# A change to a kernel

A Trainium2 kernel in raw Bass. Each change is traced through the code before it is run; then its result is given, and at the end why.

## The inputs

From the reference program:

~~~python
D_MODEL = 1024
BATCH = 1
SEQ = 256
DEPTH = 2
N_A_LAYERS = DEPTH // 2
N_B_LAYERS = DEPTH - N_A_LAYERS
POOL_WINDOWS = (2, 4, 8, 16)
N_POOL_GROUPS = len(POOL_WINDOWS)
POOL_GROUP = D_MODEL // N_POOL_GROUPS
HEAD_DIM = 64
N_HEADS = D_MODEL // HEAD_DIM
MOBA_BLOCK = 256
MOBA_TOPK = 3
Q_BLOCK = 128
NUM_BUCKETS = 32
MAX_DISTANCE = 128
D_FF = -(-8 * D_MODEL // (3 * 256)) * 256
EPS = 1e-6
DEPTH_2 = 1
F32 = jnp.float32
RMS_EPS = 1e-6
N_ATTN_HEADS = 8
ATTN_HEAD_DIM = 64
ATTN_W = N_ATTN_HEADS * ATTN_HEAD_DIM
IDX_HEADS = 16
IDX_DIM = 32
IDX_Q = IDX_HEADS * IDX_DIM
TOPK_MAX = 256
Q_BLOCK_2 = 64
N_BUCKETS = 32
RWKV_HEADS = 8
RWKV_HEAD = 64
RWKV_W = RWKV_HEADS * RWKV_HEAD
DECAY_LORA = 64
ICLR_LORA = 64
GATE_LORA = 128
RWKV_IN = 3 * RWKV_W + DECAY_LORA + ICLR_LORA + GATE_LORA
GN_EPS = 64e-5
RWKV_START = 3 * ATTN_W + IDX_Q + IDX_DIM + IDX_HEADS
N_IN = RWKV_START + RWKV_IN + 2 * D_MODEL
N_EXPERTS = 64
N_GROUPS = 8
TOPK_GROUPS = 4
MOE_TOPK = 8
def setup_inputs(seed=0):
    out = dict(first_inputs(seed))
    for name, value in second_inputs(seed + 1).items():
        if name != "x":
            out[name + "_2"] = value
    return out
def setup_inputs(seed=0):
    import zlib
    import numpy as np
    out = dict(_drawn_inputs(seed))
    spreads = {}
    factors = {'norm1_g_2': 2.681,
     'k_k_2': 47.576,
     'k_a_2': 4.667,
     'lnx_g_2': 30.829,
     'lnx_b_2': 23.595,
     'final_g_2': 7.565,
     'norm2_g_2': 4.289}
    for name, (base, spread) in spreads.items():
        noise = np.random.default_rng([zlib.crc32(name.encode()), seed]).standard_normal(out[name].shape)
        drawn = base * np.exp(spread * noise) if base else spread * noise
        out[name] = jnp.asarray(drawn.astype(out[name].dtype))
    for name, factor in factors.items():
        out[name] = (out[name] * factor).astype(out[name].dtype)
    return out
~~~

## The kernel

This version passes the check below. Parts that the changes do not touch are left out, as marked.

~~~python
import math
from contextlib import ExitStack
import numpy as np
import concourse.bass as bass
from concourse import mybir
F32 = mybir.dt.float32
BF16 = mybir.dt.bfloat16
F32R = mybir.dt.float32r
I32 = mybir.dt.int32
ALU = mybir.AluOpType
ACT = mybir.ActivationFunctionType
AX_X = mybir.AxisListType.X
P = 128
T = 256
TB = T // P
D = 1024
KC = D // P
D_FF = 2816
FFN_CHUNKS = D_FF // P
# ... lines 20 to 29 left out
EXPERTS, GROUPS, TOP_GROUPS, MOE_TOPK, EXPERT_FF = 64, 8, 4, 8, 256
ROUTED_SCALE = 2.5
# ... lines 32 to 34 left out
TAKEN = -3e38
TILE = KC * P
SLOT = 3 * TILE
RING = 11
S_FFN1 = 0
S_KVQ = S_FFN1 + FFN_CHUNKS
S_ADA = S_KVQ + 8
S_O = S_ADA + 16
S_FFN2 = S_O + 3
# ... lines 44 to 54 left out
CAP = 64
PAIRS = EXPERTS // 2
QUADS = EXPERTS // 4
# ... lines 58 to 64 left out
VEC = {}
_n = 0
for _name, _w in VEC_PARTS:
    VEC[_name] = (_n, _n + _w)
    _n += _w
N_VEC = _n
# ... lines 71 to 87 left out
    two = lambda m: np.concatenate([m, m], 0)
# ... lines 89 to 115 left out
def build(nc, xT, vec, consts, selector, inv_count, pool_w, ws, rel, lora, router, router_bias, experts, out):
    bias_line = nc.dram_tensor("bias_line", (HEADS_1 + HEADS_2, SHIFTS, 2 * T), F32, kind="Internal").ap()
    dense_rows = nc.dram_tensor("dense_rows", (EXPERTS, T), F32, kind="Internal").ap()
    with ExitStack() as ctx:
        def sb(name, shape, dt=F32):
            return ctx.enter_context(nc.sbuf_tensor(name, shape, dt))
        def sem(name):
            return ctx.enter_context(nc.semaphore(name))
        ring_at = -(-nc.sbuf_base // 32) * 32
        ring = sb("ring", [P, RING * SLOT])
        scr_at = -(-nc.sbuf_base // 32) * 32
        scr = sb("scr", [P, 14600])
        x = sb("x", [P, KC, T])
        vecs = sb("vecs", [P, N_VEC])
        con = sb("con", [P, N_CONST])
        ones = sb("ones", [P, P])
        zeros = sb("zeros", [P, 512], BF16)
        rt = sb("rt", [P, T])
        rinv = sb("rinv", [P, T])
        small = sb("small", [P, 64])
        mod = sb("mod", [P, 48])
        scale1 = sb("scale1", [P, KC])
        scale2 = sb("scale2", [P, KC])
        relw = sb("relw", [BUCKETS + 1, HEADS_1 + HEADS_2])
        banks = ctx.enter_context(nc.psum_tensor("banks", [P, 8, 512], F32))
        B = [banks[:, i, :] for i in range(8)]
        def view(lo, *dims, base=scr):
            n = int(np.prod(dims))
            v = base[:, lo:lo + n]
            if len(dims) == 2:
                return v.rearrange("p (a b) -> p a b", a=dims[0])
            if len(dims) == 3:
                return v.rearrange("p (a b c) -> p a b c", a=dims[0], b=dims[1])
            return v
        def rounded(name, at, cols):
            return nc.alloc_sbuf_tensor_at(name, [P, cols], F32R, offset=at)[:]
        def slot(n):
            return ring[:, PLACE[n] * SLOT:(PLACE[n] + 1) * SLOT]
        def vcol(name, c):
            return vecs[:, VEC[name][0] + c:VEC[name][0] + c + 1]
# ... lines 156 to 158 left out
        headones = cst("headones")
        eps, gn_eps = small[:, 0:1], small[:, 1:2]
        h = view(0, KC, T)
        sq = view(2048, KC, T)
        hp, pw_b, pw_c = view(4352, KC, PAD + T), view(6528, KC, PAD + T), view(8704, KC, PAD + T)
# ... lines 164 to 170 stand in the diff
        act_lo = [rounded(f"act_lo{q}", scr_at + 4 * (4096 + T * q), T) for q in range(1)] + [rounded("act_lo1", scr_at + 4 * 5632, T)]
        slot_lo = [rounded(f"slot_lo{q}", ring_at + 4 * SLOT * q, SLOT) for q in range(RING)]
        hq = sq
        ex, pts = view(2048, 3, 384), view(3200, 2, 384)
        nmax, rsum, rrec = small[:, 2:8], small[:, 8:14], small[:, 14:20]
        q1, k1, v1, bias1 = view(4352, KC, T), view(6400, KC, T), view(8448, TB, D), view(10496, HEADS_1, T)
# ... lines 177 to 183 stand in the diff
        csil, csig = small[:, 20:28], small[:, 28:36]
        modrow = view(12032, 3, 512)
        line_sb, sel_sb = view(13952, 2 * T), view(0, 2 * T)
        q2, k2, v2, iqT = view(2048, AC, T), view(3072, AC, T), view(4096, TB, ATTN_W), view(5120, AC, T)
        ikr, iw = view(6144, T), view(6400, TB, IDX_HEADS)
        zr = view(6432, ZR, T + 1)
        sig_a, sig_r = view(10032, KC, T), view(12080, KC, T)
        o2, rw = view(0, AC, T), view(1024, AC, T)
        in_hi = slot_lo[4][:, 0:KC * T].rearrange("p (c t) -> p c t", c=KC)
        in_lo = kv_lo
        win_hi = [rounded(f"win_hi{q}", scr_at + 4 * (10032 + TILE * q), TILE) for q in range(4)]
        v2_cols = rounded("v2_hi", scr_at + 4 * 10032, 4 * TILE)
        v2_hi = v2_cols.rearrange("p (t c m) -> p t c m", t=4, c=KC)
        v2_lo_cols = rounded("v2_lo", ring_at + 4 * (SLOT * PLACE[S_WIN + 6] + 2 * TILE), 4 * TILE)
# ... lines 198 to 238 left out
        gathered_h = [view(7506 + 2048 * q, KC, 4 * CAP) for q in range(2)]
        pick = [rounded(f"pick{q}", scr_at + 4 * (11608 + 512 * q), TB * 4 * CAP).rearrange("p (a b) -> p a b", a=TB) for q in range(2)]
        spread = [rounded(f"spread{q}", scr_at + 4 * (13656 + T * q), T) for q in range(2)]
        ident_r = rounded("ident_r", scr_at + 4 * 14168, P)
        gate_hi, gate_lo = (rounded(n, scr_at + 4 * at, TB * EXPERTS).rearrange("p (a e) -> p a e", a=TB) for n, at in (("gate_hi", 14296), ("gate_lo", 14424)))
        slot_gate = [small[:, 56 + q:57 + q] for q in range(2)]
        sig_p, gated_p, act_p, act_pt = view(4352, T), view(4608, T), view(4864, T), view(5120, 2, P)
        out_hi = rounded("out_hi", scr_at + 4 * 5376, D)
        out_lo = rounded("out_lo", scr_at + 4 * 12632, D)
        sig_s, act_s = view(6432, T), view(6688, T)
        wb = view(5 * SLOT, UNITS, T, base=ring)
        weighted = view(9216, 2, T)
        landed = [sem(f"weights_landed{i}") for i in range(RING)]
        w_used = sem("weights_used")
        x_loaded, vec_loaded, const_loaded, sel_loaded, pool_loaded = (sem(s) for s in ("x_loaded", "vec_loaded", "const_loaded", "sel_loaded", "pool_loaded"))
# ... lines 254 to 260 stand in the diff
        csig_ready, csil_ready, mod_copied, mod_turned, mod_ready = (
            sem(s) for s in ("csig_ready", "csil_ready", "mod_copied", "mod_turned", "mod_ready"))
        out_ready, out_done = sem("out_ready"), sem("out_done")
        bias2_lora_loaded, router_loaded = sem("bias2_lora_loaded"), sem("router_loaded")
        idx_ready, relu_ready, relu_used = sem("idx_ready"), sem("relu_ready"), sem("relu_used")
        iw_turned, iw_ready = sem("iw_turned"), sem("iw_ready")
        shifted, lora_in, lora_out, decay_ready, iclr_ready = (
            sem(n) for n in ("shifted", "lora_in", "lora_out", "decay_ready", "iclr_ready"))
        kk_sq, kk_norm, bonus_in, bonus_used, head_sums_ready = (sem(n) for n in ("kk_sq", "kk_norm", "bonus_in", "bonus_used", "head_sums_ready"))
        tilde_ready, turned, turned_used = (sem(n) for n in ("tilde_ready", "turned", "turned_used"))
        pair_ready, pair_used, level_m, level_x, x_copied, level_d, inv_ready = (
            sem(n) for n in ("pair_ready", "pair_used", "level_m", "level_x", "x_copied", "level_d", "inv_ready"))
        rhs_ready, rhs_copied, u_ready, u_copied, g_ready, state_ready, y_ready, y_copied = (
            sem(n) for n in ("rhs_ready", "rhs_copied", "u_ready", "u_copied", "g_ready", "state_ready", "y_ready", "y_copied"))
        gn_sq, gn_rt, rw_ready = (sem(n) for n in ("gn_sq", "gn_rt", "rw_ready"))
        KK_SUM, BONUS_SUM, GN_SUM, GN_VAR = 1, 2, 3, 4
        br_ready, mixed_ready = sem("br_ready"), sem("mixed_ready")
        logits_ready, scores_ready, gates_ready, gates_turned, gates_copied, gates_stored = (
            sem(n) for n in ("logits_ready", "scores_ready", "gates_ready", "gates_turned", "gates_copied", "gates_stored"))
        shared_landed, shared_gated, tok_turned, tok_hi_ready, tok_lo_ready = (sem(n) for n in ("shared_landed", "shared_gated", "tok_turned", "tok_hi_ready", "tok_lo_ready"))
        mask_ready, rank_ready, beyond_ready, beyond_sum, flag_ready = (sem(n) for n in ("mask_ready", "rank_ready", "beyond_ready", "beyond_sum", "flag_ready"))
        gu_landed, down_landed = [sem(f"gu_landed{u}") for u in range(UNITS)], [sem(f"down_landed{u}") for u in range(UNITS)]
        pick_turned, spread_ready = sem("pick_turned"), sem("spread_ready")
        pick_ready, gather_ready, gather_copied = sem("pick_ready"), sem("gather_ready"), sem("gather_copied")
        pair_gu, pair_sig, pair_act, pair_turned, pair_act_t, pair_down, pair_hi, pair_lo, pair_spread = (
            sem(n) for n in ("pair_gu", "pair_sig", "pair_act", "pair_turned", "pair_act_t", "pair_down", "pair_hi", "pair_lo", "pair_spread"))
        unit_landed, wb_landed = [sem(f"unit_landed{u}") for u in range(UNITS)], [sem(f"wb_landed{u}") for u in range(UNITS)]
        unit_used, dense_gu, dense_sig, dense_step, dense_act = (sem(n) for n in ("unit_used", "dense_gu", "dense_sig", "dense_step", "dense_act"))
        h_hi_ready, h_lo_ready = sem("h_hi_ready"), sem("h_lo_ready")
        kvq_w_hi, kvq_w_lo, win_w_hi, win_w_lo = (sem(n) for n in ("kvq_weights_hi", "kvq_weights_lo", "win_weights_hi", "win_weights_lo"))
        gu_hi_ready, gu_lo_ready, down_hi_ready, down_lo_ready = (sem(n) for n in ("gu_hi_ready", "gu_lo_ready", "down_hi_ready", "down_lo_ready"))
        dve_step, act_step = sem("dve_step"), sem("act_step")
        block = ctx.enter_context(nc.Block())
        LHALF = NCH * AC // 2
        def level_bank(b0, half, col):
            return banks[:, b0 + 2 * half:b0 + 2 * half + 2, col:col + LHALF // 2 * CH].rearrange("p a (j t) -> p a j t", t=CH)
        def level_half(a, half):
            return a[:, half * LHALF:(half + 1) * LHALF, :].rearrange("p (j a) t -> p a j t", a=2)
        def four_heads(b0):
# ... lines 300 to 309 stand in the diff
        BR_GROUP = 48
        W_IW, W_IK, W_ZR, W_V, W_Q, W_GATE = 0, 5, 6, 20, 24, 32
        def win_hi_of(i):
            if W_V <= i < W_Q:
                return v2_cols[:, (i - W_V) * TILE:(i - W_V + 1) * TILE]
# ... lines 315 to 325 left out
        def load_toeplitz(eng, dst, first, heads, signal):
            for a in range(P // SHIFTS):
                start = first * SHIFTS * 2 * T + P - 1 - SHIFTS * a
                src = bass.AP(bias_line.tensor, start, [[2 * T - 1, SHIFTS], [SHIFTS * 2 * T, heads], [1, T]])
                eng.dma_start(dst[SHIFTS * a:SHIFTS * (a + 1)], src).then_inc(signal, 16)
        @block.sync
        def _(sp):
# ... lines 333 to 335 left out
            sp.dma_start(vecs[:], vec).then_inc(vec_loaded, 16)
# ... lines 337 to 340 left out
            for n in range(RING):
                if n == 2:
                    sp.wait_ge(line_copied, 1)
                    heads = HEADS_1 + HEADS_2
                    sp.dma_start(bias_line, line_sb[0:heads, :].unsqueeze(1).broadcast_to([heads, SHIFTS, 2 * T])).then_inc(line_stored, 16)
                    sp.dma_start(con[:], consts).then_inc(const_loaded, 16)
                load(n)
            with sp.Fori(1, S_TURNS // RING) as i:
                for s in range(RING):
                    sp.wait_ge(w_used, RING * i + (s + 1 - RING))
                    sp.dma_start(slot(s), ws[RING * i + s]).then_inc(landed[s], 16)
# ... lines 352 to 426 left out
        def _(pe):
            def wait_slot(n):
                pe.wait_ge(landed[PLACE[n]], 16 * LOADS[n])
            def norm_sum(k):
                for g in range(4):
                    pe.wait_ge(sq_ready, 4 * k + g + 1)
                    for c in (2 * g, 2 * g + 1):
                        mm = nc.tensor.matmul(B[6][:, 0:T], ones[:], sq[:, c, :], start=(c == 0), stop=(c == KC - 1))
                mm.then_inc(ss_ready, 1)
# ... lines 436 to 451 left out
            def ffn(base, k, done):
                clear_y()
                with pe.Fori(0, 2) as i:
                    for s in range(RING + 1):
                        if s < RING:
                            w, lo, bank = gu_hi[s % 2], slot_lo[PLACE[base + s]], B[4 + s % 2]
                            pe.wait_ge(gu_lo_ready, RING * i + (done + s + 1))
                            for half in range(2):
                                for c in range(KC):
                                    part = slice(half * TILE + c * P, half * TILE + (c + 1) * P)
                                    if s == 0 and half == 0:
                                        pe.wait_ge(h_lo_ready, H_PARTS[k] + c + 1)
                                    mm = three(bank[:, half * T:(half + 1) * T], w[:, part], lo[:, part], h_hi[:, c, :], h_lo[:, c, :], c == 0, c == KC - 1)
                            mm.then_inc(gu_ready, 1)
                        if s >= 1:
                            a = (s - 1) % 2
                            w, lo = down_hi[a], slot_lo[PLACE[base + s - 1]][:, 2 * TILE:]
                            pe.wait_ge(act_ready, RING * i + (done + s))
                            pe.wait_ge(down_lo_ready, RING * i + (done + s))
                            for c in range(KC):
                                part = slice(c * P, (c + 1) * P)
                                mm = three(B[c // 2][:, c % 2 * T:c % 2 * T + T], w[:, part], lo[:, part], act_hi[a], act_lo[a], False, False)
                            mm.then_inc(w_used, 1)
# ... lines 475 to 526 left out
            def proj_three(u, stationary, moving, ready=None, n=T):
# ... lines 528 to 530 left out
                for c in range(KC):
                    if ready is not None:
                        pe.wait_ge(h_lo_ready, ready + c + 1)
# ... lines 534 to 552 left out
            pe.wait_ge(csil_ready, 1)
            attention(HEADS_1, 0, q1, k1, v1, ex, pts, B[4:5], between=modulation)
            pe.wait_ge(o_copied, HEADS_1 // 2)
            for i in range(24, 32):
# ... lines 557 to 559 left out
                for c in range(KC):
                    mm = nc.tensor.matmul(B[dc // 2][:, dc % 2 * T:dc % 2 * T + T], w[:, c * P:(c + 1) * P], h[:, c, :], start=(c == 0), stop=(c == KC - 1))
                if dc % 2:
                    mm.then_inc(res_ready, 1)
            pe.wait_ge(res_ready, 4)
# ... lines 565 to 577 stand in the diff
            def head_sums(src, b0):
                for c in range(AC):
                    mm = nc.tensor.matmul(B[b0 + c // 2][:, c % 2 * T:c % 2 * T + T], headones, src[:, c, :], start=True, stop=True)
                return mm
            def low_rank(b0, lo, src, col):
                for c in range(AC):
                    mm = nc.tensor.matmul(B[b0 + c // 2][:, c % 2 * T:c % 2 * T + T], loraw[lo, col + c * P:col + (c + 1) * P], lo_t[lo, src, :], start=True, stop=True)
# ... lines 585 to 687 left out
            def products(b0, lhs, rhs, start, stop):
# ... lines 689 to 794 left out
            done = 2 * FFN_CHUNKS
# ... lines 796 to 800 left out
            def two_quads(i, n=None):
                first, last = n == 0, n == QUADS // 2 - 1
                shared_gu, shared_down = SHARED_GATE_UP.get(n, {}), SHARED_DOWN.get(n, {})
                for k in range(4):
# ... lines 805 to 818 left out
                    if more:
                        pe.wait_ge(pick_ready, 2 * i + (q + 2))
                        if k - 1 in shared_gu:
                            pe.wait_ge(act_ready, done + shared_gu[k - 1] + 1)
# ... lines 823 to 845 left out
                    if k in shared_down:
                        pe.wait_ge(act_ready, done + shared_down[k] + 1)
# ... lines 848 to 865 left out
                            mm = expert_down(unit((s - 1) // 2), (s - 1) % 2, act_f[:, (s - 1) % 2, :])
                            if s % 2 == 0:
                                mm.then_inc(unit_used, 1)
            norm_sum(7)
        @block.scalar
# ... lines 871 to 877 stand in the diff
                    if k == 0:
# ... lines 879 to 884 stand in the diff
                if k in (1, 3, 6):
                    load_table(ACT.Sigmoid)
# ... lines 887 to 907 stand in the diff
            def evacuate(u, dst, n=T, func=ACT.Copy):
                act.wait_ge(proj_ready, u + 1)
                nc.scalar.activation(dst, PROJ_BANKS[u % 3][:, 0:n], func).then_inc(proj_used, 1)
            def attention(heads, n0, oT, ex, pts, o_banks):
                for j in range(heads + 3):
# ... lines 913 to 917 left out
                    if 2 <= j <= heads + 1:
# ... lines 919 to 922 left out
                        nc.scalar.activation(pts[:, a % 2, :], B[2 + a % 2][:, 0:384], ACT.Copy).then_inc(pts_ready, 1)
                    if j >= 3 and j % 2 == 0:
                        a = (j - 3) // 2
                        act.wait_ge(o_ready, n0 + 2 * a + 2)
                        nc.scalar.activation(oT[:, a, :], o_banks[a % len(o_banks)][:, 0:T], ACT.Copy).then_inc(o_copied, 1)
            act.wait_ge(ones_ready, 1)
            load_table(ACT.Sqrt)
            act.wait_ge(line_ready, 1)
            nc.scalar.activation(line_sb[0:HEADS_1 + HEADS_2, :], B[7][0:HEADS_1 + HEADS_2, :], ACT.Copy).then_inc(line_copied, 1)
# ... lines 932 to 941 stand in the diff
                        act.wait_ge(landed[PLACE[S_KVQ + n // 3]], 16 * LOADS[S_KVQ + n // 3])
                lo = SLOT * PLACE[S_KVQ] + t0 * TILE
                nc.scalar.activation(dst, ring[:, lo:lo + nt * TILE], ACT.Copy).then_inc(kvq_w_hi, 1)
            first_parts(v_hi[0], 0, 2)
            norm_squares(2)
            for c in range(0, KC, 2):
                act.wait_ge(h_ready, H_BASE[2] + c + 2)
                nc.scalar.activation(kv_hi[:, c:c + 2, :], h[:, c:c + 2, :], ACT.Copy).then_inc(h_hi_ready, 1)
# ... lines 950 to 952 left out
            for g in range(V_PAIRS):
# ... lines 954 to 957 left out
                if g == V_PAIRS - 2:
                    keys_queries_parts(0)
                    keys_queries_parts(1)
                    act.wait_ge(h_ready, H_BASE[2] + 2 * KC)
                    for c in range(0, KC, 2):
                        nc.scalar.activation(hq_hi[:, c:c + 2, :], hq[:, c:c + 2, :], ACT.Copy).then_inc(h_hi_ready, 1)
            for n in range(KQ_TILES):
                if n + 2 < KQ_TILES:
                    keys_queries_parts(n + 2)
                evacuate(U_K1 + n, k1[:, n, :] if n < KC else q1[:, n - KC, :])
            attention(HEADS_1, 0, h, ex, pts, B[4:5])
            act.wait_ge(w_used, S_O)
# ... lines 970 to 978 stand in the diff
                nc.scalar.activation(dst, slot(n)[:, lo:hi], ACT.Copy).then_inc(win_w_hi, 1)
            def tile_part(i):
                first_part(win_hi_of(i), S_WIN + i // 3, i % 3 * TILE, (i % 3 + 1) * TILE)
            for i in range(3):
                tile_part(i)
            norm_squares(5)
            for c in range(0, KC, 2):
                act.wait_ge(h_ready, H_BASE[5] + c + 2)
                nc.scalar.activation(in_hi[:, c:c + 2, :], h[:, c:c + 2, :], ACT.Copy).then_inc(h_hi_ready, 1)
# ... lines 988 to 1001 left out
            for i, d in enumerate(dsts):
# ... lines 1003 to 1006 left out
                if i == LO_AT:
                    act.wait_ge(shifted, 2)
                    nc.scalar.activation(lo_t[0:64, 0, :], lo_t[0:64, 0, :], ACT.Tanh).then_inc(lora_in, 1)
                    nc.scalar.activation(lo_t[:, 1, :], lo_t[:, 1, :], ACT.Sigmoid).then_inc(lora_in, 1)
                if i == DECAY_AT:
                    act.wait_ge(lora_out, 1)
                    for c in range(AC):
                        nc.scalar.activation(b1[:, c, :], B[c // 2][:, c % 2 * T:c % 2 * T + T], ACT.Sigmoid, bias=vcol("decay_w0", c)).then_inc(act_step, 1)
# ... lines 1015 to 1019 left out
                    nc.scalar.activation(b1, b1, ACT.Exp, scale=-math.exp(-0.5)).then_inc(decay_ready, 1)
# ... lines 1021 to 1086 left out
            nc.scalar.activation(dense_t[0:EXPERTS, :], B[5][0:EXPERTS, 0:T], ACT.Copy).then_inc(gates_copied, 1)
            def copy_gathered(q, step, bank):
                nc.scalar.activation(gathered_h[q % 2][:, 2 * step:2 * step + 2, :], bank.rearrange("p (c s) -> p c s", c=2), ACT.Copy).then_inc(gather_copied, 1)
            for step in range(4):
                act.wait_ge(gather_ready, step + 1)
                copy_gathered(0, step, B[4 + step])
            def two_quads(i, n=None):
                first, last = n == 0, n == QUADS // 2 - 1
                shared_gu = SHARED_GATE_UP.get(n, {})
                for k in range(4):
                    q, more = k // 2, not (last and k >= 2)
                    act.wait_ge(pair_gu, 4 * i + (k + 1))
                    nc.scalar.activation(sig_p, B[4][:, 0:T], ACT.Sigmoid).then_inc(pair_sig, 1)
                    act.wait_ge(pick_turned, 4 * i + (k + 1))
                    nc.scalar.activation(spread[k % 2], B[6][:, 0:T], ACT.Copy)
                    for j in range(2):
                        ins = nc.scalar.activation(slot_gate[k % 2][CAP * j:CAP * (j + 1), :], B[6][CAP * j:CAP * (j + 1), T + j:T + j + 1], ACT.Copy)
                    ins.then_inc(spread_ready, 1)
# ... lines 1105 to 1108 left out
                    nc.scalar.activation(act_pt, B[7][:, 0:2 * P].rearrange("p (f s) -> p f s", f=2), ACT.Copy).then_inc(pair_act_t, 1)
# ... lines 1110 to 1112 left out
                    for half in range(2):
                        act.wait_ge(pair_down, 8 * i + (2 * k + half + 1))
                        nc.scalar.activation(out_hi[:, half * 512:(half + 1) * 512], B[6 + half], ACT.Copy).then_inc(pair_hi, 1)
                    if k in shared_gu:
                        act.wait_ge(gu_ready, 2 * FFN_CHUNKS + shared_gu[k] + 1)
                        nc.scalar.activation(sig_s, B[5][:, 0:T], ACT.Sigmoid).then_inc(sig_ready, 1)
# ... lines 1119 to 1125 left out
            with act.If(overflow > 0):
                with act.Fori(0, EXPERTS // UNITS) as i:
                    for s in range(2 * UNITS):
                        act.wait_ge(dense_gu, 2 * UNITS * i + (s + 1))
                        nc.scalar.activation(sig_f[:, s % 2, :], B[4 + s % 2][:, 0:T], ACT.Sigmoid).then_inc(dense_sig, 1)
            norm_squares(7)
        @block.vector
        def _(dve):
            steps = [0]
            def then(ins):
                steps[0] += 1
                ins.then_inc(dve_step, 1)
                dve.wait_ge(dve_step, steps[0])
            def norm_scale(k, weight, dst):
                dve.wait_ge(rt_ready, k + 1)
# ... lines 1141 to 1182 stand in the diff
                for b in range(4):
                    xb = x[:, 2 * b:2 * b + 2, :]
                    nc.vector.tensor_tensor(xb, B[b].rearrange("p (a t) -> p a t", a=2), xb, ALU.add).then_inc(x_ready, 1)
            def attention(heads, n0, bias, extra, ex):
                for j in range(heads + 1):
                    if j < heads:
# ... lines 1189 to 1192 left out
                        nc.vector.scalar_tensor_tensor(e[:, 0:T], b[:, 0:T], HEAD ** -0.5, bias[:, j, :], ALU.mult, ALU.add)
                        m = nc.vector.scalar_tensor_tensor(e[:, T:T + P], b[:, T:T + P], HEAD ** -0.5, bias[:, j, P:T], ALU.mult, ALU.add)
                        m.then_inc(s_used, 1)
                        dve.wait_ge(s_used, n0 + j + 1)
                        if extra is not None:
                            then(nc.vector.tensor_tensor(e, e, extra, ALU.add))
                        nc.vector.tensor_reduce(nmax[:, k:k + 1], e[:, 0:T], AX_X, ALU.max, negate=True)
                        nc.vector.tensor_reduce(nmax[:, k + 1:k + 2], e[:, T:T + P], AX_X, ALU.max, negate=True).then_inc(max_ready, 1)
                    if j >= 1:
                        a = j - 1
                        e, k = ex[:, a % 3, :], 2 * (a % 3)
                        dve.wait_ge(exp_ready, n0 + a + 1)
# ... lines 1205 to 1215 stand in the diff
            then(nc.vector.memset(gn_eps, GN_EPS))
            nc.vector.memset(hp[:, :, 0:PAD], 0.0).then_inc(ones_ready, 1)
            dve.wait_ge(vec_loaded, 16)
            norm_scale(0, lambda c: vcol("norm_mixer0", c), lambda c: hp[:, c, PAD:])
            dve.wait_ge(h_ready, KC)
            W = PAD + T
            then(nc.vector.tensor_tensor(pw_b[:, :, 1:W], hp[:, :, 1:W], hp[:, :, 0:W - 1], ALU.add))
            then(nc.vector.tensor_tensor(pw_c[:, 2:, 3:W], pw_b[:, 2:, 3:W], pw_b[:, 2:, 1:W - 2], ALU.add))
            then(nc.vector.tensor_tensor(pw_b[:, 4:, 7:W], pw_c[:, 4:, 7:W], pw_c[:, 4:, 3:W - 4], ALU.add))
            then(nc.vector.tensor_tensor(pw_c[:, 6:, 15:W], pw_b[:, 6:, 15:W], pw_b[:, 6:, 7:W - 8], ALU.add))
            dve.wait_ge(pool_loaded, 32)
            for g in range(4):
                win = (pw_b, pw_c)[g % 2][:, 2 * g:2 * g + 2, PAD:]
# ... lines 1229 to 1243 stand in the diff
                nc.vector.tensor_tensor(dst, ring[:, lo:lo + dst.shape[-1]], hi.bitcast(F32), ALU.subtract).then_inc(kvq_w_lo, 1)
            def value_parts(g):
                second_part(g, v_lo[g], v_hi[g % 2], 2 * TILE * g)
# ... lines 1247 to 1253 stand in the diff
                if c < KC:
                    for n in (c, c + 1):
                        nc.vector.scalar_tensor_tensor(h[:, n, :], x[:, n, :], vcol("kv_norm", n), rinv[:], ALU.mult, ALU.mult).then_inc(h_ready, 1)
                if c >= 4:
                    n = c - 4
                    dve.wait_ge(h_hi_ready, (KV_PARTS + n) // 2 + 1)
                    nc.vector.tensor_tensor(kv_lo[:, n:n + 2, :], h[:, n:n + 2, :], kv_hi[:, n:n + 2, :].bitcast(F32), ALU.subtract).then_inc(h_lo_ready, 2)
            value_parts(1)
            for c in range(KC):
                nc.vector.scalar_tensor_tensor(hq[:, c, :], x[:, c, :], vcol("norm_mixer1", c), rinv[:], ALU.mult, ALU.mult).then_inc(h_ready, 1)
            value_parts(2)
            value_parts(3)
            keys_queries_parts(0)
            keys_queries_parts(1)
            for c in range(0, KC, 2):
                dve.wait_ge(h_hi_ready, (HQ_PARTS + c) // 2 + 1)
                nc.vector.tensor_tensor(hq_lo[:, c:c + 2, :], hq[:, c:c + 2, :], hq_hi[:, c:c + 2, :].bitcast(F32), ALU.subtract).then_inc(h_lo_ready, 2)
            for n in range(2, KQ_TILES):
# ... lines 1272 to 1289 stand in the diff
                last = nc.vector.scalar_tensor_tensor(x[:, c, :], x[:, c, :], vcol("final_norm", c), rinv[:], ALU.mult, ALU.mult)
                if c % 2:
                    last.then_inc(x_ready, 1)
            def norm_modulated(k, scale, shift, parts=None):
                dve.wait_ge(rt_ready, k + 1)
                then(nc.vector.reciprocal(rinv[:], rt[:]))
                for c in range(KC + 1):
                    if c < KC:
                        nc.vector.scalar_tensor_tensor(h[:, c, :], x[:, c, :], scale[:, c:c + 1], rinv[:], ALU.mult, ALU.mult).then_inc(dve_step, 1)
                    if c:
                        dve.wait_ge(dve_step, steps[0] + c)
                        nc.vector.tensor_scalar(h[:, c - 1, :], h[:, c - 1, :], mod[:, shift + c - 1:shift + c], None, ALU.add).then_inc(h_ready, 1)
                    if parts is not None and c >= 4 and c % 2 == 0:
                        parts(c - 4)
                steps[0] += KC
            def input_parts(c):
                dve.wait_ge(h_hi_ready, (IN_PARTS + c) // 2 + 1)
                nc.vector.tensor_tensor(in_lo[:, c:c + 2, :], h[:, c:c + 2, :], in_hi[:, c:c + 2, :].bitcast(F32), ALU.subtract).then_inc(h_lo_ready, 2)
# ... lines 1308 to 1318 left out
            def shift_mixed(lo, hi):
                for c in range(lo, hi):
                    nc.vector.scalar_tensor_tensor(zs[:, c, :], zs[:, c, :], vcol("tshift_mu", c), zr[:, c, 1:], ALU.mult, ALU.add).then_inc(shifted, 1)
# ... lines 1322 to 1335 left out
            def top_keys(rounds):
                for it in range(rounds):
                    for qb in range(2):
                        last = nc.vector.max(top8[:, qb, :], work[:, parts[qb]])
                    then(last)
                    for qb in range(2):
                        last = nc.vector.match_replace(work[:, parts[qb]], top8[:, qb, :], work[:, parts[qb]], TAKEN)
# ... lines 1343 to 1351 left out
            def per_chunk(fn):
                for c in range(AC):
                    last = fn(c)
# ... lines 1355 to 1362 left out
            for c in range(AC):
                last = nc.vector.tensor_scalar(b2[:, c, :], b3[:, c, :], vcol("r_k", c), None, ALU.mult)
# ... lines 1365 to 1399 left out
            nc.vector.tensor_tensor(inv, pair_bank(0), every("first"), ALU.mult).then_inc(pair_used, 1)
# ... lines 1401 to 1460 left out
            def gated_residual(first, sem_of, gate):
                for b in range(4):
                    dve.wait_ge(sem_of, first + 2 * b + 2) if first is not None else None
                    for c in (2 * b, 2 * b + 1):
                        last = nc.vector.scalar_tensor_tensor(x[:, c, :], B[b][:, c % 2 * T:c % 2 * T + T], mod[:, gate + c:gate + c + 1], x[:, c, :], ALU.mult, ALU.add)
# ... lines 1466 to 1473 left out
            for tb in range(TB):
                for g in range(GROUPS):
                    last = nc.vector.max(grp8[:, tb, g, :], choice[:, tb, g * 8:(g + 1) * 8])
            then(last)
            then(nc.vector.tensor_tensor(gsum, grp8[:, :, :, 0], grp8[:, :, :, 1], ALU.add))
            for tb in range(TB):
                last = nc.vector.max(gwork[:, tb, :], gsum[:, tb, :])
            then(last)
            then(nc.vector.tensor_copy(gtop[:, :, 0:TOP_GROUPS], gwork[:, :, 0:TOP_GROUPS]))
            for tb in range(TB):
                last = nc.vector.match_replace(gwork[:, tb, :], gtop[:, tb, :], gsum[:, tb, :], TAKEN)
# ... lines 1485 to 1488 left out
            for tb in range(TB):
                last = nc.vector.max(gtop[:, tb, :], choice[:, tb, :])
            then(last)
            for tb in range(TB):
                last = nc.vector.match_replace(cwork[:, tb, :], gtop[:, tb, :], choice[:, tb, :], TAKEN)
# ... lines 1494 to 1499 left out
            for tb in range(TB):
                last = nc.vector.tensor_scalar(sel_e[:, tb, :], sel_e[:, tb, :], den[:, tb:tb + 1], ROUTED_SCALE, ALU.mult, ALU.mult)
# ... lines 1502 to 1511 left out
            def build_pick(buf, e):
                by_token = rank_e[:, :, e] if isinstance(e, slice) else rank_e[:, :, bass.ds(e, 4)]
                slots = cst("slots").unsqueeze(1).unsqueeze(1).broadcast_to([P, TB, 4, CAP])
                dst = pick[buf].rearrange("p a (e s) -> p a e s", e=4)
# ... lines 1516 to 1522 left out
            base = steps[0]
            def two_quads(i, n=None):
                first, last = n == 0, n == QUADS // 2 - 1
                shared_gu = SHARED_GATE_UP.get(n, {})
                for k in range(4):
# ... lines 1528 to 1537 left out
                    for half in range(2):
                        dve.wait_ge(pair_hi, 8 * i + (2 * k + half + 1))
                        part = (slice(None), slice(half * 512, (half + 1) * 512))
                        ins = nc.vector.tensor_tensor(out_lo[part], B[6 + half], out_hi[part].bitcast(F32), ALU.subtract)
# ... lines 1542 to 1555 left out
            with dve.If(overflow > 0):
                with dve.Fori(0, EXPERTS // UNITS) as i:
                    for s in range(2 * UNITS):
                        gu = B[4 + s % 2]
# ... lines 1560 to 1571 left out
            for c in range(KC):
                last = nc.vector.scalar_tensor_tensor(x[:, c, :], x[:, c, :], vcol("final_g", c), rinv[:], ALU.mult, ALU.mult)
# ... lines 1574 to 1591 left out
def columns(v):
    return np.asarray(v).reshape(-1, P).T
def layout(i):
    i = {k: np.asarray(v) for k, v in i.items()}
    vecs = {"norm_mixer0": i["norm_mixer"][0], "norm_mixer1": i["norm_mixer"][1], "norm_ffn0": i["norm_ffn"][0],
# ... lines 1597 to 1619 left out
    gu = np.concatenate([gate.reshape(n, KC, P, EXPERT_FF), up.reshape(n, KC, P, EXPERT_FF)], 3).transpose(0, 2, 1, 3).reshape(n, P, KC * 2 * EXPERT_FF)
# ... lines 1621 to 1645 left out
~~~

## The check

Each version is built for the chip and then run in the instruction-level simulator with its race detector on. The run must end, and the outputs must be finite and agree with the reference within bounds. A version can fail by a data race, a semaphore race, a deadlock, NaN or inf, wrong values, a read of memory that it has not written, or a refusal by the build. The simulator fills memory that was never written with NaN and refuses most reads of bytes that still belong to an earlier tile.

## Change 1, to the kernel above

~~~diff
--- before.py
+++ after.py
@@ -164,7 +164,8 @@
         icnt, poolw = view(10880, 4, T), view(11904, 4, 2, T)
         sig_f, gated, act_f = view(4352, 2, T), view(4864, 2, T), view(5376, 2, T)
         h_hi = rounded("h_hi", scr_at + 4 * 5888, KC * T).rearrange("p (c t) -> p c t", c=KC)
-        h_lo = rounded("h_lo", scr_at + 4 * 2048, KC * T).rearrange("p (c t) -> p c t", c=KC)
+        h_lo = rounded("h_lo", scr_at, KC * T).rearrange("p (c t) -> p c t", c=KC)
+        up_r = view(2048, T)
         gu_hi = [rounded(f"gu_hi{q}", scr_at + 4 * (7936 + 2 * TILE * q), 2 * TILE) for q in range(2)]
         down_hi = [rounded(f"down_hi{q}", scr_at + 4 * (12032 + TILE * q), TILE) for q in range(2)]
         act_hi = [rounded(f"act_hi{q}", scr_at + 4 * (14080 + T * q), T) for q in range(2)]
@@ -177,7 +178,7 @@
         kv_hi = rounded("kv_hi", scr_at + 4 * 4352, KC * T).rearrange("p (c t) -> p c t", c=KC)
         kv_lo = rounded("kv_lo", scr_at, KC * T).rearrange("p (c t) -> p c t", c=KC)
         hq_hi = slot_lo[PLACE[S_KVQ + 1]][:, 0:KC * T].rearrange("p (c t) -> p c t", c=KC)
-        hq_lo = h_lo
+        hq_lo = rounded("hq_lo", scr_at + 4 * 2048, KC * T).rearrange("p (c t) -> p c t", c=KC)
         v_hi = [rounded(f"v_hi{q}", scr_at + 4 * at, 2 * TILE) for q, at in enumerate((6400, 10496))]
         v_lo = [rounded(f"v_lo{g}", ring_at + 4 * (SLOT * PLACE[S_KVQ] + 2 * TILE * g), 2 * TILE) for g in range(KC // 2)]
         kq_hi = [slot_lo[PLACE[S_KVQ]][:, q * TILE:(q + 1) * TILE] for q in range(3)]
@@ -254,7 +255,7 @@
         sq_ready, ss_ready, rt_ready, h_ready, x_ready = (sem(s) for s in ("sq_ready", "ss_ready", "rt_ready", "h_ready", "x_ready"))
         ones_ready, line_ready, line_copied, line_stored, bias_loaded = (sem(s) for s in ("ones_ready", "line_ready", "line_copied", "line_stored", "bias_loaded"))
         pool_d, pool_y = sem("pool_d"), sem("pool_y")
-        gu_ready, sig_ready, act_ready = sem("gu_ready"), sem("sig_ready"), sem("act_ready")
+        gu_ready, gr_ready, sig_ready, act_ready = (sem(s) for s in ("gu_ready", "gr_ready", "sig_ready", "act_ready"))
         proj_ready, proj_used, res_ready = sem("proj_ready"), sem("proj_used"), sem("res_ready")
         s_ready, s_used, max_ready, exp_ready, p_ready, pt_ready, pts_ready, o_ready, o_copied = (
             sem(s) for s in ("s_ready", "s_used", "max_ready", "exp_ready", "p_ready", "pt_ready", "pts_ready", "o_ready", "o_copied"))
@@ -300,10 +301,12 @@
             return banks[:, b0:b0 + 2, 0:2 * CH].rearrange("p a (b t) -> p a b t", t=CH)
         def by_bank(a):
             return a.rearrange("p (a b) t -> p a b t", a=2)
-        H_BASE = [0, 8, 16, 32, 40, 40, 48, 56]
+        H_BASE = {2: 8, 5: 24, 6: 32}
         H_PARTS = {1: 0, 3: 3 * KC}
         KV_PARTS, HQ_PARTS, IN_PARTS = KC, 2 * KC, 4 * KC
         O2_PARTS, RW_PARTS, MIXED_PARTS = 5 * KC, 5 * KC + AC, 6 * KC
+        def mod_products(q):
+            return B[(4, 5, 0, 7)[q]][:, 0:12]
         PROJ_BANKS = [B[4], B[5], B[7]]
         U_V1, U_K1, U_Q1 = 0, 8, 16
         U_Z = 24
@@ -565,13 +568,14 @@
             pe.sem_inc(w_used, 3)
             pe.wait_ge(mod_copied, 4)
             for q in range(4):
+                if q == 2:
+                    norm_sum(3)
                 for j in range(3):
                     for t in range(4):
                         row = slice(32 * q, 32 * q + 1)
-                        mm = nc.tensor.matmul(B[4 + q][:, 4 * j + t:4 * j + t + 1], modrow[row, j, t * P:(t + 1) * P], ones[row, 0:1], start=True, stop=True)
+                        mm = nc.tensor.matmul(mod_products(q)[:, 4 * j + t:4 * j + t + 1], modrow[row, j, t * P:(t + 1) * P], ones[row, 0:1], start=True, stop=True)
             mm.then_inc(mod_turned, 1)
             pe.wait_ge(mod_ready, 1)
-            norm_sum(3)
             ffn(S_FFN2, 3, FFN_CHUNKS)
             norm_sum(4)
             norm_sum(5)
@@ -871,7 +875,7 @@
         def _(act):
             def load_table(func):
                 nc.scalar.activation(small[:, 60:61], eps, func)
-            def norm_squares(k):
+            def norm_squares(k, weight=None):
                 if k:
                     load_table(ACT.Sqrt)
                 for g in range(4):
@@ -879,6 +883,9 @@
                         act.wait_ge(x_loaded, 16)
                     else:
                         act.wait_ge(x_ready, 4 * (k - 1) + g + 1)
+                    if weight is not None:
+                        nc.scalar.activation(h_hi[:, 2 * g, :], x[:, 2 * g, :], ACT.Copy, scale=vcol(weight, 2 * g))
+                        nc.scalar.activation(h_hi[:, 2 * g + 1, :], x[:, 2 * g + 1, :], ACT.Copy, scale=vcol(weight, 2 * g + 1)).then_inc(h_hi_ready, 1)
                     nc.scalar.activation(sq[:, 2 * g:2 * g + 2, :], x[:, 2 * g:2 * g + 2, :], ACT.Square).then_inc(sq_ready, 1)
                 act.wait_ge(ss_ready, k + 1)
                 nc.scalar.activation(rt[:], B[6][:, 0:T], ACT.Sqrt, scale=1.0 / D, bias=eps).then_inc(rt_ready, 1)
@@ -887,21 +894,18 @@
             def ffn_start(base):
                 act.wait_ge(landed[PLACE[base]], 16 * LOADS[base])
                 nc.scalar.activation(gu_hi[0], slot(base)[:, 0:2 * TILE], ACT.Copy).then_inc(gu_hi_ready, 1)
-            def ffn(base, k, done):
+            def ffn(base, done):
                 def first_part(dst, s, lo, hi, signal):
                     nc.scalar.activation(dst, slot(base + s)[:, lo:hi], ACT.Copy).then_inc(signal, 1)
                 def split_gate_up(s, i):
                     act.wait_ge(landed[PLACE[base + s]], 16 * i + 16 * LOADS[base + s])
                     first_part(gu_hi[s % 2], s, 0, 2 * TILE, gu_hi_ready)
-                for c in range(0, KC, 2):
-                    act.wait_ge(h_ready, H_BASE[k] + c + 2)
-                    nc.scalar.activation(h_hi[:, c:c + 2, :], h[:, c:c + 2, :], ACT.Copy).then_inc(h_hi_ready, 1)
                 with act.Fori(0, 2) as i:
                     for s in range(RING):
                         if s + 1 < RING:
                             split_gate_up(s + 1, i)
-                        act.wait_ge(gu_ready, RING * i + (done + s + 1))
-                        nc.scalar.activation(sig_f[:, s % 2, :], B[4 + s % 2][:, 0:T], ACT.Sigmoid).then_inc(sig_ready, 1)
+                        act.wait_ge(gr_ready, RING * i + (done + s + 1))
+                        nc.scalar.activation(sig_f[:, s % 2, :], gated[:, s % 2, :], ACT.Sigmoid).then_inc(sig_ready, 1)
                         first_part(down_hi[s % 2], s, 2 * TILE, SLOT, down_hi_ready)
                     with act.If(i < 1):
                         split_gate_up(0, 1)
@@ -932,10 +936,10 @@
             norm_squares(0)
             act.wait_ge(pool_d, 4)
             ffn_start(S_FFN1)
-            norm_squares(1)
+            norm_squares(1, "norm_ffn0")
             act.wait_ge(vec_loaded, 16)
             nc.scalar.activation(csig, vecs[:, VEC["c"][0]:VEC["c"][1]], ACT.Sigmoid).then_inc(csig_ready, 1)
-            ffn(S_FFN1, 1, 0)
+            ffn(S_FFN1, 0)
             def first_parts(dst, t0, nt):
                 for n in range(t0, t0 + nt):
                     if n % 3 == 0:
@@ -970,9 +974,9 @@
             for q in range(4):
                 nc.scalar.activation(modrow[32 * q:32 * q + 1, :, :], banks[32 * q:32 * q + 1, 5:8, :], ACT.Copy).then_inc(mod_copied, 1)
             ffn_start(S_FFN2)
-            norm_squares(3)
+            norm_squares(3, "norm_ffn1")
             act.wait_ge(mod_turned, 1)
-            ffn(S_FFN2, 3, FFN_CHUNKS)
+            ffn(S_FFN2, FFN_CHUNKS)
             norm_squares(4)
             def first_part(dst, n, lo, hi):
                 act.wait_ge(landed[PLACE[n]], 16 * LOADS[n])
@@ -1141,42 +1145,48 @@
                 then(nc.vector.reciprocal(rinv[:], rt[:]))
                 for c in range(KC):
                     nc.vector.scalar_tensor_tensor(dst(c), x[:, c, :], weight(c), rinv[:], ALU.mult, ALU.mult).then_inc(h_ready, 1)
-            def ffn(base, done, k, weight, meanwhile=None):
+            def ffn(base, done, k, weight, residual_pair, h_free, columns=None, meanwhile=None):
                 def second_part(hi, s, lo, to, signal):
                     nc.vector.tensor_tensor(slot_lo[PLACE[base + s]][:, lo:to], slot(base + s)[:, lo:to], hi.bitcast(F32), ALU.subtract).then_inc(signal, 1)
                 def split_gate_up(s, i):
                     dve.wait_ge(gu_hi_ready, RING * i + (done + s + 1))
                     second_part(gu_hi[s % 2], s, 0, 2 * TILE, gu_lo_ready)
-                split_gate_up(0, 0)
+                for b in range(5):
+                    if b < 4:
+                        residual_pair(b)
+                    if b == 1:
+                        split_gate_up(0, 0)
+                        h_free()
+                    if b:
+                        dve.wait_ge(h_hi_ready, H_PARTS[k] // 2 + b)
+                        for c in (2 * b - 2, 2 * b - 1):
+                            nc.vector.scalar_tensor_tensor(h_lo[:, c, :], x[:, c, :], vcol(weight, c), h_hi[:, c, :].bitcast(F32), ALU.mult, ALU.subtract).then_inc(h_lo_ready, 1)
                 dve.wait_ge(rt_ready, k + 1)
                 then(nc.vector.reciprocal(rinv[:], rt[:]))
-                for c in range(0, KC + 4, 2):
-                    if c < KC:
-                        for n in (c, c + 1):
-                            nc.vector.scalar_tensor_tensor(h[:, n, :], x[:, n, :], weight(n), rinv[:], ALU.mult, ALU.mult).then_inc(h_ready, 1)
-                    if c >= 4:
-                        n = c - 4
-                        dve.wait_ge(h_hi_ready, (H_PARTS[k] + n) // 2 + 1)
-                        nc.vector.tensor_tensor(h_lo[:, n:n + 2, :], h[:, n:n + 2, :], h_hi[:, n:n + 2, :].bitcast(F32), ALU.subtract).then_inc(h_lo_ready, 2)
+                if columns is not None:
+                    columns()
                 act_raw = act_f[:, 0, :]
                 with dve.Fori(0, 2) as i:
                     for s in range(RING):
                         if s + 1 < RING:
                             split_gate_up(s + 1, i)
-                        dve.wait_ge(sig_ready, RING * i + (done + s + 1))
                         gu, a = B[4 + s % 2], s % 2
                         def step(n, ins):
                             ins.then_inc(dve_step, 1)
-                            dve.wait_ge(dve_step, 3 * RING * i + (steps[0] + 3 * s + n + 1))
-                        step(0, nc.vector.tensor_tensor(gated[:, a, :], gu[:, 0:T], sig_f[:, a, :], ALU.mult))
-                        step(1, nc.vector.tensor_tensor(act_raw, gated[:, a, :], gu[:, T:2 * T], ALU.mult))
-                        step(2, nc.vector.tensor_copy(act_hi[a], act_raw))
+                            dve.wait_ge(dve_step, 4 * RING * i + (steps[0] + 4 * s + n + 1))
+                        dve.wait_ge(gu_ready, RING * i + (done + s + 1))
+                        nc.vector.tensor_tensor(gated[:, a, :], gu[:, 0:T], rinv[:], ALU.mult).then_inc(gr_ready, 1)
+                        nc.vector.tensor_tensor(up_r, gu[:, T:2 * T], rinv[:], ALU.mult).then_inc(dve_step, 1)
+                        dve.wait_ge(sig_ready, RING * i + (done + s + 1))
+                        step(1, nc.vector.tensor_tensor(gated[:, a, :], gated[:, a, :], sig_f[:, a, :], ALU.mult))
+                        step(2, nc.vector.tensor_tensor(act_raw, gated[:, a, :], up_r, ALU.mult))
+                        step(3, nc.vector.tensor_copy(act_hi[a], act_raw))
                         nc.vector.tensor_tensor(act_lo[a], act_raw, act_hi[a].bitcast(F32), ALU.subtract).then_inc(act_ready, 1)
                         dve.wait_ge(down_hi_ready, RING * i + (done + s + 1))
                         second_part(down_hi[a], s, 2 * TILE, SLOT, down_lo_ready)
                     with dve.If(i < 1):
                         split_gate_up(0, 1)
-                steps[0] += 3 * FFN_CHUNKS
+                steps[0] += 4 * FFN_CHUNKS
                 if meanwhile is not None:
                     meanwhile()
                 dve.wait_ge(w_used, base + FFN_CHUNKS)
@@ -1205,11 +1215,10 @@
                         then(nc.vector.reciprocal(rrec[:, k:k + 2], rsum[:, k:k + 2]))
                         nc.vector.tensor_scalar(e[:, 0:T], e[:, 0:T], rrec[:, k:k + 1], None, ALU.mult)
                         nc.vector.tensor_scalar(e[:, T:T + P], e[:, T:T + P], rrec[:, k + 1:k + 2], None, ALU.mult).then_inc(p_ready, 1)
-            def residual(first):
-                for b in range(4):
-                    dve.wait_ge(res_ready, first + b + 1)
-                    xb = x[:, 2 * b:2 * b + 2, :]
-                    nc.vector.tensor_tensor(xb, B[b].rearrange("p (a t) -> p a t", a=2), xb, ALU.add).then_inc(x_ready, 1)
+            def attention_residual(b):
+                dve.wait_ge(res_ready, b + 1)
+                xb = x[:, 2 * b:2 * b + 2, :]
+                nc.vector.tensor_tensor(xb, B[b].rearrange("p (a t) -> p a t", a=2), xb, ALU.add).then_inc(x_ready, 1)
             nc.vector.memset(ones[:], 1.0)
             nc.vector.memset(zeros[:], 0.0)
             nc.vector.memset(eps, EPS)
@@ -1229,15 +1238,12 @@
                 hg = h[:, 2 * g:2 * g + 2, :]
                 then(nc.vector.tensor_tensor(hg, win, icnt[:, g:g + 1, :].broadcast_to([P, 2, T]), ALU.mult))
                 nc.vector.tensor_tensor(hg, hg, hp[:, 2 * g:2 * g + 2, PAD:], ALU.subtract).then_inc(pool_d, 1)
-            for g in range(4):
+            def pool_residual(g):
                 dve.wait_ge(pool_y, g + 1)
                 for e in range(2):
                     c = 2 * g + e
                     last = nc.vector.scalar_tensor_tensor(x[:, c, :], B[g][:, e * T:(e + 1) * T], vcol("pool_scale", c), x[:, c, :], ALU.mult, ALU.add)
                 last.then_inc(x_ready, 1)
-            dve.wait_ge(csig_ready, 1)
-            nc.vector.tensor_tensor(csil, csig, vecs[:, VEC["c"][0]:VEC["c"][1]], ALU.mult).then_inc(csil_ready, 1)
-            dve.wait_ge(line_stored, 16)
             def second_part(n, dst, hi, at):
                 dve.wait_ge(kvq_w_hi, n + 1)
                 lo = SLOT * PLACE[S_KVQ] + at
@@ -1247,7 +1253,9 @@
             def keys_queries_parts(n):
                 i = KC + n
                 second_part(V_PAIRS + n, slot_lo[PLACE[S_KVQ + i // 3]][:, i % 3 * TILE:(i % 3 + 1) * TILE], kq_hi[n % 3], i * TILE)
-            ffn(S_FFN1, 0, 1, lambda c: vcol("norm_ffn0", c), meanwhile=lambda: value_parts(0))
+            ffn(S_FFN1, 0, 1, "norm_ffn0", pool_residual, lambda: dve.wait_ge(line_stored, 16), meanwhile=lambda: value_parts(0))
+            dve.wait_ge(csig_ready, 1)
+            nc.vector.tensor_tensor(csil, csig, vecs[:, VEC["c"][0]:VEC["c"][1]], ALU.mult).then_inc(csil_ready, 1)
             dve.wait_ge(rt_ready, 3)
             then(nc.vector.reciprocal(rinv[:], rt[:]))
             for c in range(0, KC + 4, 2):
@@ -1272,18 +1280,17 @@
                 keys_queries_parts(n)
             dve.wait_ge(bias_loaded, 16 * P // SHIFTS)
             attention(HEADS_1, 0, bias1, None, ex)
-            residual(0)
-            dve.wait_ge(mod_turned, 1)
-            by_row = lambda a: a.rearrange("p (j q t) -> p j q t", j=3, q=4)
-            for q in range(4):
-                products = B[4 + q][:, 0:12].rearrange("p (j t) -> p j t", j=3)
-                ins = nc.vector.tensor_tensor(by_row(mod[:])[:, :, q, :], products, by_row(vecs[:, VEC["ada_b"][0]:VEC["ada_b"][1]])[:, :, q, :], ALU.add)
-            ins.then_inc(mod_ready, 1)
-            dve.wait_ge(mod_ready, 1)
-            for dst, col, g in ((scale1, 8, "norm1_g"), (scale2, 32, "norm2_g")):
-                last = nc.vector.scalar_tensor_tensor(dst[:], mod[:, col:col + 8], 1.0, vecs[:, VEC[g][0]:VEC[g][1]], ALU.add, ALU.mult)
-            then(last)
-            ffn(S_FFN2, FFN_CHUNKS, 3, lambda c: vcol("norm_ffn1", c))
+            def modulation_columns():
+                dve.wait_ge(mod_turned, 1)
+                by_row = lambda a: a.rearrange("p (j q t) -> p j q t", j=3, q=4)
+                for q in range(4):
+                    ins = nc.vector.tensor_tensor(by_row(mod[:])[:, :, q, :], mod_products(q).rearrange("p (j t) -> p j t", j=3), by_row(vecs[:, VEC["ada_b"][0]:VEC["ada_b"][1]])[:, :, q, :], ALU.add)
+                ins.then_inc(mod_ready, 1)
+                dve.wait_ge(mod_ready, 1)
+                for dst, col, g in ((scale1, 8, "norm1_g"), (scale2, 32, "norm2_g")):
+                    last = nc.vector.scalar_tensor_tensor(dst[:], mod[:, col:col + 8], 1.0, vecs[:, VEC[g][0]:VEC[g][1]], ALU.add, ALU.mult)
+                then(last)
+            ffn(S_FFN2, FFN_CHUNKS, 3, "norm_ffn1", attention_residual, lambda: dve.wait_ge(res_ready, 4), modulation_columns)
             dve.wait_ge(rt_ready, 5)
             then(nc.vector.reciprocal(rinv[:], rt[:]))
             for c in range(KC):
~~~

### Trace

1. The diff, in order.
- `h_lo` moves from scr columns 2048..4096 to 0..2048; `up_r` is new at 2048..2304.
- `hq_lo` becomes its own tensor at 2048..4096.
- Semaphore `gr_ready` is added.
- `H_BASE` becomes `{2: 8, 5: 24, 6: 32}`; `mod_products(q)` selects banks 4, 5, 0, 7.
- PE: `norm_sum(3)` moves between q=1 and q=2.
- ACT: `norm_squares` gains `weight` and writes `h_hi`; `ffn` drops its h copy, waits `gr_ready`, and applies Sigmoid to `gated`.
- DVE: `ffn` takes over the residual, writes `h_lo` from `x`, and multiplies PSUM by `rinv` per chunk. There are four `dve_step` increments per chunk.
- DVE: `residual` is split into per-pair functions; `csil` moves after the first ffn; the modulation code becomes `columns`.

2. Algebra. Formerly h = x·w·rinv. Now `h_hi` is x·w rounded, and `h_lo` is `x*vcol - h_hi`. `rinv` depends on the token only, which is the free axis of the gate and up products, so `gu*rinv` gives the same gate and up. Sigmoid reads the scaled gate, `gated*sig_f` is the silu, and multiplying by `up_r` gives the activation. The values agree up to rounding.

3. `h_lo` over `h`, FFN 1. Does it overwrite pool inputs that PE still reads? At b=1 DVE has passed `pool_y` 1 and 2 and writes chunks 0 and 1, the inputs of group 0. At b=4 it writes chunks 6 and 7 after `pool_y` 4. Each pair is written only after its own group's product. `sel_sb`, also at column 0, was already overlaid by `h`.

4. `h_lo` over `h`, FFN 2. `h` is then the attention output, and every output-projection product reads all eight chunks. `h_free` is `dve.wait_ge(res_ready, 4)`, placed at b==1 before the first `h_lo` write. `res_ready` is incremented on odd `dc`, so 4 covers the last product. Closed.

5. `h_hi` region 5888..7936. In round 1, `hp` is 4352..6528 and `pw_b` is 6528..8704. ACT has passed `pool_d` 4 before `ffn_start`, after DVE's last reads there. In round 3, `q1` and `k1` lie there. ACT waits `x_ready` 9.., which follows `res_ready`, which follows the attention products. `vcol(weight, ..)` is read by ACT before its own `vec_loaded` wait. However, DVE waited `vec_loaded` before `norm_scale(0)`, and `pool_d` carries that order to ACT. The scale is a [P,1] pointer operand, which the Trainium skill lists for ACTIVATE.

6. Counts. `h_hi_ready`: 4 (k=1), 4 (kv), 4 (hq), then 4 (k=3). DVE waits `H_PARTS[k] // 2 + b`, so 1..4 and 13..16. `h_lo_ready` rises by one per chunk, eight per norm, and PE waits `H_PARTS[k]+c+1`: 1..8 and 25..32. `h_ready`: 8 from norm 0, then 16 for kv and hq, giving 24. So base 8 for k=2 and 24 for k=5; one modulated norm adds 8, giving 32 for k=6. Norm 4's printed body writes `x` and raises `x_ready`. Other uses of `H_BASE` in left-out lines cannot be read.

7. Does the interleaved start deadlock? In round 1 DVE does pairs 0 and 1, then waits `gu_hi_ready` 1. ACT gives that in `ffn_start` after `pool_d` 4, before any `x_ready` wait. `line_stored` comes from SP after `line_copied`, earlier on ACT. At b=1 DVE needs `h_hi_ready` 1, which ACT posts after `x_ready` 1. At b=4 only pair 3 is needed, already posted. In round 3 `ffn_start(S_FFN2)` follows the `modrow` copies, which need PE's modulation rows and no residual. The `w_used` threshold for slot 49 in a ring of 11 is 39, below `S_O`=46, which ACT has already waited. No cycle.

8. PE in round 3. q=0 writes B[4], q=1 writes B[5], and `norm_sum(3)` writes B[6], all after `mod_copied` 4, so ACT's reads of banks 5:8 are over. Can q=2 into B[0] hit the residual read of B[0]? `norm_sum(3)` waits `sq_ready` 13..16, which ACT posts after `x_ready` 9..12, so all four residual reads are complete. The four row positions go to four different banks, avoiding the Trainium skill's row-tile warning in the PSUM page. `ffn` then begins after `mod_ready`, so `clear_y` does not touch B[0] before DVE has read it. ACT needs `ss_ready` 4 to finish `norm_squares(3)`, and PE now gives it before waiting `mod_ready`; DVE needs `rt_ready` 4 before `columns`. That order is consistent.

9. FFN chunk loop, i=0, s=0. DVE waits `gu_ready` 1, writes `gated[0]` (`gr_ready` 1), then writes `up_r` (`dve_step` +1). ACT waits `gr_ready` 1, reads `gated[0]`, and posts `sig_ready` 1. DVE then overwrites `gated[0]` in place. Is its own write visible? `sig_ready` follows ACT's read, which follows `gr_ready`, posted at that write's completion. Step 1 waits base+2, step 2 base+3, step 3 base+4, so `up_r` is complete before step 2. At s=5 the values are base+22..24; at i=1, s=10 the last is base+44+44=base+88, matching `4 * FFN_CHUNKS`.

10. Reuse across chunks. PE's chunk s+2 into the same bank waits `gu_lo_ready` s+3, posted in DVE's trip s+1 after the bank reads of trip s. At the wrap, chunk 10 and chunk 11 both use B[4], `gated[0]` and `act_hi[0]`. `split_gate_up(0, 1)` comes at the end of trip 10, after the reads, and PE waits `gu_lo_ready` 12. `gu_ready` 12 follows the down product of chunk 10 on PE, where the Trainium skill's TensorE page gives program-order completion. So `act_hi[0]` is free. ACT overwriting `gu_hi` or `down_hi` after `gr_ready` is safe because DVE posts it after `gu_ready`.

11. `up_r` over `sq[:, 0, :]`. PE's sum reads `sq` until `ss_ready`; DVE passes `rt_ready`, later on that chain, before any `up_r` write. The next `sq` write waits `x_ready` after the loop. `hq_lo` keeps its old place, so the later query split is unchanged.

12. Tail of ACT's first ffn: `first_parts(v_hi[0], 0, 2)` writes 6400..8448 over `h_hi` and `gu_hi[0]`. ACT's last wait is `gr_ready` 22, which follows `gu_ready` 22, so every gate and up product is finished. Closed.

13. Moved reads. `csil` now follows ffn 1; PE waits `csil_ready` only before attention, so it is late but met. `line_sb` (13952..14464) overlaps `down_hi[1]` and `act_hi`. DVE passes `line_stored` in `h_free` before its first `gr_ready`, which gates ACT's `down_hi` writes, and before its own `act_hi` writes. `columns` increments `steps` before the loop reads it.

14. Weighing. The riskiest new access is the PE write of modulation products into B[0]; it is closed by `norm_sum(3)` and its `sq_ready` waits. Next is `h_lo` over the attention output, closed by `dve.wait_ge(res_ready, 4)`. No fault was found in the printed lines; the remaining doubt is unseen users of `H_BASE` or `h_ready`. The forecast is a pass.

Verdict before the run: it passes the check (chance of passing: 88 in 100).

### Result

The version passed the check. It also gave the right result on a Trainium2 chip.

## Why change 1 passed

A near version failed with a data race:

~~~text
PsumBankConflict: PSUM bank conflict (core 0): PE WRITE(banks) and the earlier PE WRITE(banks) both use PSUM bank 4, partitions 0-31, and nothing orders them: the earlier instruction is PE instruction #2489 and engine PE is only synchronized with PE instructions through #2477. PSUM collision: two Tensor Engine matmuls from different row tiles (stationary operands at SBUF partitions 0 and 64, tiling mode 32x128) write the same PSUM bank quadrant (partitions 0-127 and 0-127) without ordering. The PE array runs different row tiles of one tiling mode concurrently; on trn2 this is NRT error 1004 (PSUM_COLLISION) at 4 or more fp32 columns per matmul and silently wrong sums at 1-2 columns.
[cut]
~~~

From that version to this one:

~~~diff
--- before.py
+++ after.py
@@ -307,5 +307,5 @@
         O2_PARTS, RW_PARTS, MIXED_PARTS = 5 * KC, 5 * KC + AC, 6 * KC
         def mod_products(q):
-            return B[4 + q % 2][:, 16 * (q // 2):16 * (q // 2) + 12]
+            return B[(4, 5, 0, 7)[q]][:, 0:12]
         PROJ_BANKS = [B[4], B[5], B[7]]
         U_V1, U_K1, U_Q1 = 0, 8, 16
~~~

The weak point is the four groups of modulation products. Their operands sit in `slice(32 * q, 32 * q + 1)`, so each q is a different row tile. The PSUM page states that different row tiles may not access one bank at the same time and that software must keep them apart.

The line that does so is `return B[(4, 5, 0, 7)[q]][:, 0:12]`: four row tiles, four banks, with B[6] left to `norm_sum`.

The near version used `B[4 + q % 2]`, so q = 0 and q = 2 both wrote bank 4, in disjoint columns. The message reports bank 4 with operands at partitions 0 and 64, which fits that pair. The printed difference leaves `norm_sum(3)` in place between q = 1 and q = 2; those matmuls did not count as ordering, since PE was synchronized only through #2477.

Using B[0] adds a risk of its own: DVE's residual reads it. `norm_sum(3)` waits `sq_ready` 13 to 16, which ACT raises only after `x_ready` 9 to 12, so the q = 2 write comes after all four reads. B[5] and B[7] are freed by `pe.wait_ge(mod_copied, 4)`.

The trace in hindsight. The forecast was right. Step 8 decided it: four row positions in four banks, and B[0] free through `sq_ready` 13 to 16. The recounts hold: `h_hi_ready` 13 to 16, `h_lo_ready` 25 to 32, `w_used` 39 against 46, and `dve_step` base+88 from four per chunk over 22 chunks. Step 6 left open unseen users of `H_BASE` and `h_ready`; the passing run settles that for the checker, and the chip's right result supports it there. Step 14 ranked B[0] as riskiest and gave the row-tile rule only one sentence in step 8, though that rule is what the near version broke.

To carry over. When matmuls whose operands start at different 32-partition row positions are moved to other PSUM banks, check that no two row tiles of one tiling mode write the same PSUM bank quadrant without a wait that covers the earlier matmul or an explicit drain between them, even in disjoint columns and with other matmuls between them. Then check that each new bank's earlier readers have finished.
